# Reordering the start of the NSA stage: the gate tail, the first query projection and the first attention fronts

A Trainium2 kernel in Tile, reviewed for correctness before it was run.

## The reference

~~~python
import jax, jax.numpy as jnp
from jax import lax
import numpy as np
D_MODEL = 1024
BATCH = 1
SEQ = 512
DEPTH = 2
N_A_LAYERS = DEPTH // 2
N_B_LAYERS = DEPTH - N_A_LAYERS
D_FF = 2816
EPS = 1e-6
NEG = -1e30
M_HEADS = 8
M_DV = D_MODEL // M_HEADS
M_DQK = M_DV // 2
M_CHUNK = 64
N_QH = 16
N_KVH = 4
HEAD_DIM = 64
CMP_BLOCK = 32
CMP_STRIDE = 16
CMP_HIDDEN = 256
SEL_BLOCK = 64
SEL_TOPK = 16
WINDOW = 512
Q_BLOCK = 64
FORCE_SCORE = 1e4
kernel_name = "yoco_mlstm_nsa_macaron"
def rmsnorm(x, g):
    xf = x.astype(jnp.float32)
    y = xf * lax.rsqrt(jnp.mean(xf * xf, axis=-1, keepdims=True) + EPS)
    return (y * g.astype(jnp.float32)).astype(x.dtype)
def swiglu(h, w_in, w_out):
    a, b = jnp.split(h @ w_in, 2, axis=-1)
    return (jax.nn.silu(a) * b) @ w_out
def masked_softmax(s, mask):
    s = jnp.where(mask, s.astype(jnp.float32), NEG)
    e = jnp.where(mask, jnp.exp(s - jnp.max(s, axis=-1, keepdims=True)), 0.0)
    z = jnp.sum(e, axis=-1, keepdims=True)
    return e / jnp.where(z > 0, z, 1.0)
def mlstm_mixer(h, w_in, b_if, g_head, w_out):
    B, T, _ = h.shape
    H, L = M_HEADS, M_CHUNK
    NC = T // L
    qk_w, v_w = H * M_DQK, H * M_DV
    proj = h @ w_in
    q, k, v, ig, fg, og = jnp.split(
        proj, [qk_w, 2 * qk_w, 2 * qk_w + v_w, 2 * qk_w + v_w + H, 2 * qk_w + v_w + 2 * H], axis=-1)
    def to_chunks(a, d):
        return a.astype(jnp.float32).reshape(B, NC, L, H, d).transpose(0, 3, 1, 2, 4)
    q = to_chunks(q, M_DQK) * (M_DQK ** -0.5)
    k = to_chunks(k, M_DQK)
    v = to_chunks(v, M_DV)
    bif = b_if.astype(jnp.float32)
    log_i = to_chunks(ig, 1)[..., 0] + bif[0][:, None, None]
    log_f = jax.nn.log_sigmoid(to_chunks(fg, 1)[..., 0] + bif[1][:, None, None])
    b = jnp.cumsum(log_f, axis=-1)
    g_tot = b[..., -1]
    a = g_tot[..., None] - b + log_i
    m_loc = jnp.max(a, axis=-1)
    w_loc = jnp.exp(a - m_loc[..., None])
    C_loc = jnp.einsum('bhcl,bhclk,bhclv->bhckv', w_loc, k, v)
    n_loc = jnp.einsum('bhcl,bhclk->bhck', w_loc, k)
    def step(carry, inp):
        C, n, m = carry
        g, Cl, nl, ml = inp
        m_new = jnp.maximum(g + m, ml)
        s_old = jnp.exp(g + m - m_new)
        s_new = jnp.exp(ml - m_new)
        C_new = s_old[..., None, None] * C + s_new[..., None, None] * Cl
        n_new = s_old[..., None] * n + s_new[..., None] * nl
        return (C_new, n_new, m_new), (C, n, m)
    init = (jnp.zeros((B, H, M_DQK, M_DV), jnp.float32),
            jnp.zeros((B, H, M_DQK), jnp.float32),
            jnp.zeros((B, H), jnp.float32))
    xs = (jnp.moveaxis(g_tot, 2, 0), jnp.moveaxis(C_loc, 2, 0),
          jnp.moveaxis(n_loc, 2, 0), jnp.moveaxis(m_loc, 2, 0))
    _, (C_prev, n_prev, m_prev) = lax.scan(step, init, xs)
    C_prev = jnp.moveaxis(C_prev, 0, 2)
    n_prev = jnp.moveaxis(n_prev, 0, 2)
    m_prev = jnp.moveaxis(m_prev, 0, 2)
    causal = jnp.tril(jnp.ones((L, L), bool))
    D = jnp.where(causal, b[..., :, None] - b[..., None, :] + log_i[..., None, :], -jnp.inf)
    inter = b + m_prev[..., None]
    m_t = jnp.maximum(inter, jnp.max(D, axis=-1))
    W = jnp.exp(D - m_t[..., None]) * jnp.einsum('bhctk,bhcsk->bhcts', q, k)
    s_inter = jnp.exp(inter - m_t)
    num = (s_inter[..., None] * jnp.einsum('bhctk,bhckv->bhctv', q, C_prev)
           + jnp.einsum('bhcts,bhcsv->bhctv', W, v))
    den = s_inter * jnp.einsum('bhctk,bhck->bhct', q, n_prev) + jnp.sum(W, axis=-1)
    h_out = num / jnp.maximum(jnp.abs(den), jnp.exp(-m_t))[..., None]
    h_out = h_out.astype(h.dtype).transpose(0, 2, 3, 1, 4).reshape(B, T, H, M_DV)
    h_out = rmsnorm(h_out, g_head).reshape(B, T, H * M_DV)
    return (h_out * jax.nn.sigmoid(og)) @ w_out
def nsa_shared_kv(s, kv_norm, kv_w, cmp_pe, cmp_w1, cmp_w2, k_norm):
    B, T, _ = s.shape
    n_cmp = (T - CMP_BLOCK) // CMP_STRIDE + 1
    kv = rmsnorm(s, kv_norm) @ kv_w
    kc, vc, ks, vs, kw, vw = [a.reshape(B, T, N_KVH, HEAD_DIM) for a in jnp.split(kv, 6, axis=-1)]
    idx = jnp.arange(n_cmp)[:, None] * CMP_STRIDE + jnp.arange(CMP_BLOCK)[None, :]
    def compress(a, pe, w1, w2):
        blk = a[:, idx] + pe[:, None, :]
        flat = blk.transpose(0, 1, 3, 2, 4).reshape(B, n_cmp, N_KVH, CMP_BLOCK * HEAD_DIM)
        return jax.nn.silu(flat @ w1) @ w2
    k_cmp = rmsnorm(compress(kc, cmp_pe[0], cmp_w1[0], cmp_w2[0]), k_norm[0])
    v_cmp = compress(vc, cmp_pe[1], cmp_w1[1], cmp_w2[1])
    ks = rmsnorm(ks, k_norm[1])
    kw = rmsnorm(kw, k_norm[2])
    return (k_cmp, v_cmp, ks, vs, kw, vw)
def cmp_sel_overlap(n_cmp, n_sel):
    c0 = jnp.arange(n_cmp) * CMP_STRIDE
    s0 = jnp.arange(n_sel) * SEL_BLOCK
    ov = (c0[:, None] < s0[None, :] + SEL_BLOCK) & (c0[:, None] + CMP_BLOCK > s0[None, :])
    return ov.astype(jnp.float32)
def nsa_mixer(h, kv, w_in, q_norm, w_out):
    k_cmp, v_cmp, k_sel, v_sel, k_win, v_win = kv
    B, T, _ = h.shape
    G = N_QH // N_KVH
    n_cmp = k_cmp.shape[1]
    n_sel = T // SEL_BLOCK
    top = min(SEL_TOPK, n_sel)
    proj = h @ w_in
    q = proj[..., :N_QH * HEAD_DIM].reshape(B, T, N_KVH, G, HEAD_DIM)
    q = rmsnorm(q, q_norm) * (HEAD_DIM ** -0.5)
    gates = jax.nn.sigmoid(proj[..., N_QH * HEAD_DIM:].astype(jnp.float32)).reshape(B, T, 3, N_KVH, G)
    overlap = cmp_sel_overlap(n_cmp, n_sel)
    cmp_end = jnp.arange(n_cmp) * CMP_STRIDE + CMP_BLOCK - 1
    sel_id = jnp.arange(n_sel)
    ks_blk = k_sel.reshape(B, n_sel, SEL_BLOCK, N_KVH, HEAD_DIM).transpose(0, 3, 1, 2, 4)
    vs_blk = v_sel.reshape(B, n_sel, SEL_BLOCK, N_KVH, HEAD_DIM).transpose(0, 3, 1, 2, 4)
    kw_pad = jnp.pad(k_win, ((0, 0), (WINDOW, 0), (0, 0), (0, 0)))
    vw_pad = jnp.pad(v_win, ((0, 0), (WINDOW, 0), (0, 0), (0, 0)))
    b_ix = jnp.arange(B)[:, None, None, None]
    h_ix = jnp.arange(N_KVH)[None, None, :, None]
    dt = v_sel.dtype
    def block(qb):
        s0 = qb * Q_BLOCK
        t = s0 + jnp.arange(Q_BLOCK)
        qq = lax.dynamic_slice_in_dim(q, s0, Q_BLOCK, axis=1)
        gb = lax.dynamic_slice_in_dim(gates, s0, Q_BLOCK, axis=1).astype(dt)
        s_c = jnp.einsum('bqhgd,bchd->bqhgc', qq, k_cmp)
        p_c = masked_softmax(s_c, (cmp_end[None, :] <= t[:, None])[None, :, None, None, :])
        o_c = jnp.einsum('bqhgc,bchd->bqhgd', p_c.astype(dt), v_cmp)
        imp = jnp.einsum('bqhgc,cj->bqhj', p_c, overlap)
        valid = (sel_id[None, :] * SEL_BLOCK <= t[:, None])
        cur = (t // SEL_BLOCK)[:, None]
        forced = (sel_id[None, :] == 0) | (sel_id[None, :] == cur) | (sel_id[None, :] == cur - 1)
        score = jnp.where((forced & valid)[None, :, None, :], FORCE_SCORE,
                          jnp.where(valid[None, :, None, :], imp, -1.0))
        val, idx = lax.top_k(score, top)
        k_g = ks_blk[b_ix, h_ix, idx]
        v_g = vs_blk[b_ix, h_ix, idx]
        pos = idx[..., None] * SEL_BLOCK + jnp.arange(SEL_BLOCK)
        m_s = (pos <= t[None, :, None, None, None]) & (val >= 0)[..., None]
        s_s = jnp.einsum('bqhgd,bqhksd->bqhgks', qq, k_g).reshape(B, Q_BLOCK, N_KVH, G, top * SEL_BLOCK)
        p_s = masked_softmax(s_s, m_s.reshape(B, Q_BLOCK, N_KVH, 1, top * SEL_BLOCK))
        o_s = jnp.einsum('bqhgn,bqhnd->bqhgd', p_s.astype(dt),
                         v_g.reshape(B, Q_BLOCK, N_KVH, top * SEL_BLOCK, HEAD_DIM))
        k_w = lax.dynamic_slice_in_dim(kw_pad, s0, WINDOW + Q_BLOCK, axis=1)
        v_w = lax.dynamic_slice_in_dim(vw_pad, s0, WINDOW + Q_BLOCK, axis=1)
        kpos = s0 - WINDOW + jnp.arange(WINDOW + Q_BLOCK)
        m_w = (kpos[None, :] <= t[:, None]) & (kpos[None, :] > t[:, None] - WINDOW) & (kpos[None, :] >= 0)
        s_w = jnp.einsum('bqhgd,bkhd->bqhgk', qq, k_w)
        p_w = masked_softmax(s_w, m_w[None, :, None, None, :])
        o_w = jnp.einsum('bqhgk,bkhd->bqhgd', p_w.astype(dt), v_w)
        return (gb[:, :, 0, :, :, None] * o_c + gb[:, :, 1, :, :, None] * o_s
                + gb[:, :, 2, :, :, None] * o_w)
    o = lax.map(block, jnp.arange(T // Q_BLOCK))
    o = jnp.moveaxis(o, 0, 1).reshape(B, T, N_QH * HEAD_DIM)
    return o @ w_out
def setup_inputs(seed: int = 0) -> dict:
    key = jax.random.key(seed)
    k = jax.random.split(key, 20)
    f32 = jnp.float32
    def w(kk, shape, fan_in):
        return jax.random.normal(kk, shape, f32) * fan_in ** -0.5
    def gain(kk, shape):
        return 1.0 + 0.02 * jax.random.normal(kk, shape, f32)
    a_in = 2 * M_HEADS * M_DQK + M_HEADS * M_DV + 2 * M_HEADS + D_MODEL
    b_in = N_QH * HEAD_DIM + 3 * N_QH
    nb = jax.random.normal(k[6], (N_A_LAYERS, 2, M_HEADS), f32)
    return {
        "x": jax.random.normal(k[0], (BATCH, SEQ, D_MODEL), f32),
        "ffn_norm": gain(k[1], (DEPTH, 2, D_MODEL)),
        "ffn_w_in": w(k[2], (DEPTH, 2, D_MODEL, 2 * D_FF), D_MODEL),
        "ffn_w_out": w(k[3], (DEPTH, 2, D_FF, D_MODEL), D_FF),
        "mix_norm": gain(k[4], (DEPTH, D_MODEL)),
        "a_w_in": w(k[5], (N_A_LAYERS, D_MODEL, a_in), D_MODEL),
        "a_b_if": jnp.stack([-1.0 + 0.1 * nb[:, 0], 3.0 + 0.5 * nb[:, 1]], axis=1),
        "a_g_head": gain(k[7], (N_A_LAYERS, M_HEADS, M_DV)),
        "a_w_out": w(k[8], (N_A_LAYERS, M_HEADS * M_DV, D_MODEL), M_HEADS * M_DV),
        "kv_norm": gain(k[9], (D_MODEL,)),
        "kv_w": w(k[10], (D_MODEL, 6 * N_KVH * HEAD_DIM), D_MODEL),
        "cmp_pe": 0.02 * jax.random.normal(k[11], (2, CMP_BLOCK, HEAD_DIM), f32),
        "cmp_w1": w(k[12], (2, CMP_BLOCK * HEAD_DIM, CMP_HIDDEN), CMP_BLOCK * HEAD_DIM),
        "cmp_w2": w(k[13], (2, CMP_HIDDEN, HEAD_DIM), CMP_HIDDEN),
        "k_norm": gain(k[14], (3, HEAD_DIM)),
        "b_w_in": w(k[15], (N_B_LAYERS, D_MODEL, b_in), D_MODEL),
        "b_q_norm": gain(k[16], (N_B_LAYERS, HEAD_DIM)),
        "b_w_out": w(k[17], (N_B_LAYERS, N_QH * HEAD_DIM, D_MODEL), N_QH * HEAD_DIM),
    }
def reference(x, ffn_norm, ffn_w_in, ffn_w_out, mix_norm, a_w_in, a_b_if, a_g_head, a_w_out,
              kv_norm, kv_w, cmp_pe, cmp_w1, cmp_w2, k_norm, b_w_in, b_q_norm, b_w_out):
    h = x
    kv = None
    for layer in range(DEPTH):
        h = h + 0.5 * swiglu(rmsnorm(h, ffn_norm[layer, 0]), ffn_w_in[layer, 0], ffn_w_out[layer, 0])
        hn = rmsnorm(h, mix_norm[layer])
        if layer < N_A_LAYERS:
            h = h + mlstm_mixer(hn, a_w_in[layer], a_b_if[layer], a_g_head[layer], a_w_out[layer])
        else:
            j = layer - N_A_LAYERS
            h = h + nsa_mixer(hn, kv, b_w_in[j], b_q_norm[j], b_w_out[j])
        h = h + 0.5 * swiglu(rmsnorm(h, ffn_norm[layer, 1]), ffn_w_in[layer, 1], ffn_w_out[layer, 1])
        if layer == N_A_LAYERS - 1:
            kv = nsa_shared_kv(h, kv_norm, kv_w, cmp_pe, cmp_w1, cmp_w2, k_norm)
    return h
_drawn_inputs = setup_inputs
def setup_inputs(seed=0):
    import zlib
    import numpy as np
    out = dict(_drawn_inputs(seed))
    spreads = {}
    factors = {'ffn_norm': 3.202,
     'a_g_head': 5.597,
     'kv_norm': 8.0,
     'cmp_pe': 8.0,
     'k_norm': 8.0,
     'b_q_norm': 8.0}
    for name, (base, spread) in spreads.items():
        noise = np.random.default_rng([zlib.crc32(name.encode()), seed]).standard_normal(out[name].shape)
        drawn = base * np.exp(spread * noise) if base else spread * noise
        out[name] = __import__('jax').numpy.asarray(drawn.astype(out[name].dtype))
    for name, factor in factors.items():
        out[name] = (out[name] * factor).astype(out[name].dtype)
    return out
~~~

## The kernel before

This version passed the check below.

Parts that the change does not touch are left out, as marked.

~~~python
from collections import deque
from contextlib import ExitStack
from itertools import chain
import numpy as np
import concourse.bass as bass
import concourse.tile as tile
from concourse import mybir
F32 = mybir.dt.float32
F32R = mybir.dt.float32r
BF16 = mybir.dt.bfloat16
I32 = mybir.dt.int32
AF = mybir.ActivationFunctionType
ALU = mybir.AluOpType
AX = mybir.AxisListType
PSUM = bass.MemoryType.PSUM
P = 128
T = 512
D = 1024
KB = D // P
FF = 2816
FB = FF // P
BIG = 7
THIRDS = ((0, 8), (8, 15), (15, 22))
H = 8
EPS = 1e-6
NEG = -1e30
NTB = T // P
QH, KVH, HD = 16, 4, 64
CW = 32
NCMP = 31
BANK = ((0, 0), (1, 0), (2, 0), (1, 384))
SEG = tuple(512 * b + c for b, c in BANK)
G_FFN, G_MIX, G_KV, G_HEAD, G_K, G_Q, G_PE, G_BIF, G_N = 0, 32, 48, 56, 64, 67, 68, 100, 101
C_ID, C_CAUS, C_CAUST, C_CMP, C_BD, C_BD2, C_MASKG, C_SEL, C_N = 0, 128, 256, 384, 512, 640, 642, 644, 652
def run(gen):
    for _ in gen:
        pass
# ... lines 38 to 62 left out
class Net:
    def __init__(self, ctx, tc, a, order=None):
        self.tc, self.nc, self.a, self.ctx = tc, tc.nc, a, ctx
        pool = lambda name, **k: ctx.enter_context(tc.tile_pool(name=name, **k))
# ... lines 67 to 74 left out
    def load_weight(self):
# ... lines 76 to 84 left out
        raw = self.wp.tile([P, 1024], F32, name="wraw", tag="wraw", bufs=2)
# ... lines 86 to 89 left out
        hi = self.wp.tile([P, 1024], F32R, name="whi", tag="whi")
        lo = self.wp.tile([P, 1024], F32R, name="wlo", tag="wlo")
# ... lines 92 to 116 left out
    def setup(self):
        nc, a, c = self.nc, self.a, self.const
        self.h = [self.hp.tile([P, T], F32, name=f"h{b}") for b in range(KB)]
        self.g = c.tile([P, G_N], F32, name="gains")
        nc.sync.dma_start(self.g, a["gains"])
        self.cst = c.tile([P, C_N], F32, name="cst")
# ... lines 123 to 129 left out
        self.ones = c.tile([P, P], F32, name="ones")
        nc.vector.memset(self.ones, 1.0)
        nc.scalar.activation(c.tile([P, 1], F32, name="warm"), self.ones[:, :1], AF.Copy)
    def norm_in(self, gcol, ssq=True, loaded=False):
        nc = self.nc
        x, acc = [], []
        if ssq:
            acc = [self.sp.tile([P, T], F32, name=f"ssq{i}", tag=f"ssq{i}") for i in range(2)]
        def parts(b):
            hi = self.xp.tile([P, T], F32R, name="xhi", tag="xhi")
            lo = self.xp.tile([P, T], F32R, name="xlo", tag="xlo")
# ... lines 141 to 144 left out
        def squares(b):
# ... lines 146 to 148 left out
            else:
                sq = self.sp.tile([P, T], F32, name="sq", tag="sq", bufs=2)
# ... lines 151 to 162 left out
    def rsqrt(self, pool, out, v, tag):
        nc = self.nc
        TS, STT = nc.vector.tensor_scalar, nc.vector.scalar_tensor_tensor
        t = pool.tile([P, out.shape[1]], F32, name="rq", tag=tag, bufs=2)
# ... lines 167 to 173 left out
    def rstd_columns(self, acc, cp):
        for tb in range(NTB):
            self.mm(cp[:, tb:tb + 1], acc[:, tb * P:(tb + 1) * P], self.ones[:, :1], True, True)
        v = self.sp.tile([P, NTB], F32, name="rv", tag="rv")
        self.nc.vector.tensor_scalar(v, cp[:, :NTB], 1.0 / D, EPS, op0=ALU.mult, op1=ALU.add)
        rc = self.sp.tile([P, NTB], F32, name="rc", tag="rc")
        self.rsqrt(self.sp, rc, v, "rt")
        return rc, v
    def rstd_rows(self, rc, ps):
        for tb in range(NTB):
            self.mm(ps[:, tb * P:(tb + 1) * P], rc[:, tb:tb + 1].to_broadcast([P, P]), self.ident, True, True)
        r = self.sp.tile([P, T], F32, name="r", tag="r")
        self.nc.scalar.copy(r, ps)
        return r
    def head_scale(self, pool, cv, sq, var, n):
# ... lines 189 to 191 left out
        cs = pool.tile([P, NTB, 2], F32, name="cs", tag="cs", bufs=2)
        nc.vector.scalar_tensor_tensor(cs, var[:, :, None].to_broadcast([P, NTB, 2]), n * EPS, cv, op0=ALU.mult, op1=ALU.add)
        c = pool.tile([P, NTB, 2], F32, name="c", tag="c", bufs=KB)
# ... lines 195 to 197 left out
    def ffn(self, i, r=None):
        nc, tc = self.nc, self.tc
        with ExitStack() as ctx:
            pp = ctx.enter_context(tc.tile_pool(name=f"fps{i}", bufs=6, space=PSUM, reuse_waits="tile"))
            gp = ctx.enter_context(tc.tile_pool(name=f"fg{i}", bufs=8, reuse_waits="tile"))
            nc.vector.memset(gp.tile([P, 96], F32, name="home", tag="home", bufs=1)[:, :1], 0.0)
            x, ssq = self.norm_in(G_FFN + i * KB, r is None, i == 0)
            ps_mm = lambda: pp.tile([P, T], F32, name="pmm", tag="mm")
            def gate(pa, pb):
                t = gp.tile([P, T], F32, name="ft", tag="ft", bufs=2)
                u = gp.tile([P, T], F32, name="fu", tag="fu", bufs=2)
# ... lines 209 to 212 left out
                hi = gp.tile([P, T], F32R, name="ghi", tag="ghi")
                lo = gp.tile([P, T], F32R, name="glo", tag="glo")
                self.split(t, hi, lo)
                gs.append((hi, lo))
            for k0, k1 in THIRDS:
                gs, late = [], []
                for p in range(k0, k1):
# ... lines 220 to 222 left out
                    if p == 0:
                        order.sort()
                    for n, (k, j) in enumerate(order):
                        if p == 1 and n == KB and r is None:
                            r = self.rstd_rows(rc, ps_mm())
# ... lines 228 to 248 left out
    def mlstm(self):
        nc, tc = self.nc, self.tc
        TT, STT, TS = nc.vector.tensor_tensor, nc.vector.scalar_tensor_tensor, nc.vector.tensor_scalar
        with ExitStack() as ctx:
            pp = ctx.enter_context(tc.tile_pool(name="mps", bufs=1, space=PSUM, reuse_waits="tile"))
            mp = ctx.enter_context(tc.tile_pool(name="ms", bufs=1, reuse_waits="tile"))
            ps_mm = lambda: pp.tile([P, T], F32, name="pmm", tag="mm", bufs=2)
            ps_nm = lambda: pp.tile([P, T], F32, name="pnm", tag="nm", bufs=1)
            row = lambda n, tag, bufs=1: mp.tile([H, T], F32, name=n, tag=tag, bufs=bufs)
            x, ssq = self.norm_in(G_MIX)
            sel = mp.tile([P, H], F32R, name="sel")
            nc.scalar.activation(sel, self.cst[:, C_SEL:C_SEL + H], AF.Copy)
            pick = lambda h: sel[:, h:h + 1].to_broadcast([P, P])
            hot = mp.tile([P, 168], F32R, name="hot")
            nc.scalar.activation(hot, self.cst[:, C_ID:C_ID + 1].to_broadcast([P, 168]), AF.Copy, scale=0.0)
            nc.scalar.activation(hot[:, 39:40], self.ones[:, :1], AF.Copy)
            def pair(name, src):
                t = mp.tile([P, T], F32R, name=name, tag="rows", bufs=2)
# ... lines 267 to 271 left out
            pg = pp.tile([P, T], F32, name="pg", tag="S", bufs=3)
# ... lines 273 to 276 left out
            def gates():
                rows = mp.tile([40, T], F32, name="rows", tag="tmp", bufs=3)
# ... lines 279 to 284 left out
                gt = mp.tile([P, NTB, 40], F32, name="gt")
# ... lines 286 to 289 left out
                t1, t2, t3 = (mp.tile([P, NTB, H], F32, name=n) for n in ("t1", "t2", "t3"))
# ... lines 291 to 307 left out
                F, M = (row(n, "big", BIG) for n in ("F", "M"))
                one = lambda a: self.ones[a:a + H, :1].to_broadcast([H, T])
                um = mp.tile([40, T], F32, name="um", tag="tmp", bufs=3)
# ... lines 311 to 321 left out
                uc = mp.tile([P, NTB, H], F32, name="uc")
                nc.scalar.copy(uc, up[:, :, :H])
                e2 = mp.tile([P, NTB, H], F32, name="e2")
                nc.scalar.activation(e2, up[:, :, 32:], AF.Exp, scale=-2.0)
                gated.extend((uc, e2))
            def project_qk(half):
                for j in range(2):
                    for kind in range(2):
# ... lines 330 to 334 left out
                        s = mp.tile([P, T], F32, name="qks", tag="tmp", bufs=3)
# ... lines 336 to 339 left out
                        for e in range(2):
                            a, b = slice(64 * e, 64 * e + 64), slice(64 - 64 * e, 128 - 64 * e)
                            if kind == 0:
                                hi, lo = (mp.tile([P, T], F32R, name=n, tag="q", bufs=8) for n in ("qh", "ql"))
# ... lines 344 to 347 left out
                            else:
                                t = mp.tile([P, T], F32R, name="kk", tag="k", bufs=4)
                                self.split(s[a], t[a], t[b])
                                qk[1, 4 * half + 2 * j + e] = t
            def project_v(half):
                ps = [pp.tile([P, T], F32, name="vps", tag="S", bufs=3) for _ in range(3)] + [ps_mm()]
# ... lines 354 to 361 left out
                for tb in range(NTB):
                    hi = mp.tile([P, T], F32R, name="vh", tag="v", bufs=8)
                    lo = mp.tile([P, T], F32R, name="vl", tag="v", bufs=8)
# ... lines 365 to 367 left out
            def project_og(half):
                for m in range(4 * half, 4 * half + 4):
# ... lines 370 to 374 left out
                    s = mp.tile([P, T], F32, name="sig", tag="sig", bufs=8)
                    TT(s, ps, r, op=ALU.mult)
                    sig[m] = s
            def decay(h):
                nm = ps_nm()
                self.mm(nm, pick(h), nM, True, True)
                E = mp.tile([P, 1280], F32, name="E", tag="big", bufs=BIG)
                dg = mp.tile([P, NTB, P], F32, name="dg", tag="tmp", bufs=3)
# ... lines 383 to 390 left out
            def heads(half):
                first = 4 * half
                E, sums = decay(first), []
                d = dm[half] = pp.tile([P, T], F32, name="dm", tag="dm", bufs=1)
                def total(row, src, last, *tags):
                    hi, lo = (self.sp.tile([P, T], F32R, name=n, tag=t, bufs=k) for n, (t, k) in zip(("th", "tl"), tags))
# ... lines 397 to 403 left out
                for h in range(first, first + 4):
                    q, k = qk[0, h], qk[1, h]
                    S = [pp.tile([P, T], F32, name="S", tag="S", bufs=3) for _ in range(3)]
# ... lines 407 to 414 left out
                    hi = mp.tile([P, 1280], F32R, name="Wh", tag="big", bufs=BIG)
                    lo = mp.tile([P, 1280], F32R, name="Wl", tag="big", bufs=BIG)
# ... lines 417 to 423 left out
                    pn = pp.tile([P, T], F32, name="pn", tag="pn", bufs=1)
# ... lines 425 to 431 left out
                    n = mp.tile([P, T], F32, name="num", tag="num", bufs=5)
                    nc.scalar.copy(n, pn)
                    sq = mp.tile([P, T], F32, name="sqn", tag="tmp", bufs=3)
# ... lines 435 to 439 left out
                    E = nE
# ... lines 441 to 443 left out
            def finish(half):
                d = dm[half]
                s = mp.tile([40, T], F32, name="ds", tag="tmp", bufs=3)
# ... lines 447 to 450 left out
                dc = mp.tile([P, NTB, H], F32, name="dc", tag="dc", bufs=2)
                cf = mp.tile([P, NTB, H], F32, name="cf", tag="cf", bufs=2)
# ... lines 453 to 463 left out
                for h in range(4 * half, 4 * half + 4):
# ... lines 465 to 469 left out
                    hi = self.xp.tile([P, T], F32R, name="yhi", tag="xhi")
                    lo = self.xp.tile([P, T], F32R, name="ylo", tag="xlo")
# ... lines 472 to 490 left out
            for n in (4, 10, 8, 8):
                next(g)
                for _ in range(n):
                    next(rest)
            run(g)
            nM, uc, e2 = gated
            run(rest)
            def sigmoids(half):
                for m in range(4 * half, 4 * half + 4):
                    tc.keep_in_program_order(nc.scalar.activation(sig[m], sig[m], AF.Sigmoid))
            rest = chain(project_og(0), project_qk(1))
            weave(heads(0), rest, 1.45)
            run(rest)
            sigmoids(0)
            weave(project_v(1), finish(0), 0.25)
# ... lines 506 to 508 left out
            weave(finish(1), rest, 5)
            run(rest)
            run(project_out(1))
    def kv(self):
        nc, tc = self.nc, self.tc
        TT, STT, TS = nc.vector.tensor_tensor, nc.vector.scalar_tensor_tensor, nc.vector.tensor_scalar
        kvp = self.ctx.enter_context(tc.tile_pool(name="kv", bufs=1, reuse_waits="tile"))
        self.K = [kvp.tile([P, 2, T], F32R, name=f"K{h}") for h in range(KVH)]
        self.V = [kvp.tile([P, 2 * KVH, 2 * HD], F32R, name=f"V{tb}") for tb in range(NTB)]
        self.KC = kvp.tile([P, KVH, CW], F32R, name="KC")
        self.VC = kvp.tile([P, KVH, 2, 2 * HD], F32R, name="VC")
        late = ExitStack()
        lp = late.enter_context(tc.tile_pool(name="cs", bufs=1, side="right", reuse_waits="tile"))
        lpp = late.enter_context(tc.tile_pool(name="cps", bufs=1, side="right", space=PSUM, reuse_waits="tile"))
        aux = lambda shape: lpp.tile(shape, F32, name="paux", tag="aux", bufs=2)
        A = [lp.tile([P, KVH, T], F32, name=f"A{kind}") for kind in range(2)]
        def compress():
            n = KVH * NCMP
            for kind in range(2):
                av = A[kind].rearrange("p h (c s) -> p s h c", s=16)
                for half in range(2):
                    F = lp.tile([P, 8, KVH, NCMP], F32, name="F", tag="F", bufs=1)
# ... lines 531 to 533 left out
                    Fh = lp.tile([P, 8, n], F32R, name="Fh", tag="Fh", bufs=1)
                    Fl = lp.tile([P, 8, n], F32R, name="Fl", tag="Fl", bufs=1)
# ... lines 536 to 546 left out
                hid = lp.tile([P, 256], F32, name="hid", tag="hid")
# ... lines 548 to 554 left out
                ht = lp.tile([P, 2, KVH, rep, CW], F32, name="ht", tag="F")
# ... lines 556 to 559 left out
                hh = lp.tile([P, 2, KVH, rep * CW], F32R, name="hh", tag="Fh")
                hl = lp.tile([P, 2, KVH, rep * CW], F32R, name="hl", tag="Fl")
# ... lines 562 to 564 left out
                if kind == 0:
# ... lines 566 to 570 left out
                    sq, f, kn = (lp.tile([P, P], F32, name=nm, tag=nm) for nm in ("csq", "cf", "ckn"))
# ... lines 572 to 578 left out
                    kh = lp.tile([P, P], F32R, name="ckh", tag="ckh")
                    nc.scalar.activation(kh, kn, AF.Copy)
                    KC = self.KC.rearrange("p h c -> p (h c)")
# ... lines 582 to 584 left out
                else:
# ... lines 586 to 591 left out
                    vm = lp.tile([64, KVH, 2, HD], F32, name="vm", tag="F")
                    TT(vm, vp[:, :, None, :].to_broadcast([64, KVH, 2, HD]),
                       self.cst[:64, C_MASKG:C_MASKG + 2][:, None, :, None].to_broadcast([64, KVH, 2, HD]), op=ALU.mult)
                    for i in range(2):
                        V = self.VC[64 * i:64 * i + 64]
# ... lines 597 to 600 left out
        with ExitStack() as ctx:
            pp = ctx.enter_context(tc.tile_pool(name="kps", bufs=1, space=PSUM, reuse_waits="tile"))
            mp = ctx.enter_context(tc.tile_pool(name="ks", bufs=1, reuse_waits="tile"))
            ps_mm = lambda: pp.tile([P, T], F32, name="pmm", tag="mm", bufs=6)
            x, ssq = self.norm_in(G_KV)
            def take(b, ps):
# ... lines 607 to 613 left out
                sq = mp.tile([P, T], F32, name="ksq", tag="ksq", bufs=2)
                nc.scalar.activation(sq, ps, AF.Square)
                f = self.head_scale(mp, aux([P, NTB, 2]), sq, var, HD)
                fb = mp.tile([P, NTB, 2, HD], F32, name="kfb", tag="ksq", bufs=2)
# ... lines 618 to 622 left out
                kn = mp.tile([P, T], F32, name="kn", tag="kn", bufs=2)
                nc.scalar.copy(kn, fp)
                STT(kn, ps, self.g[:, G_K + 1 + br:G_K + 2 + br], kn, op0=ALU.mult, op1=ALU.mult)
                for j in range(2):
                    K = self.K[2 * (b % 2) + j]
# ... lines 628 to 653 left out
            for t in held:
                run(t)
            for tb in range(NTB):
                pv = ps4[tb].rearrange("p (h d) -> p h d", d=HD)
                V = self.V[tb]
# ... lines 659 to 661 left out
    def nsa(self):
        nc, tc = self.nc, self.tc
        TT, STT, TS = nc.vector.tensor_tensor, nc.vector.scalar_tensor_tensor, nc.vector.tensor_scalar
        with ExitStack() as ctx:
            pp = ctx.enter_context(tc.tile_pool(name="nps", bufs=1, space=PSUM, reuse_waits="tile"))
            mp = ctx.enter_context(tc.tile_pool(name="ns", bufs=1, reuse_waits="tile"))
            ps_mm = lambda: pp.tile([P, T], F32, name="pmm", tag="S", bufs=5)
            ps_t = lambda: pp.tile([P, T], F32, name="pt", tag="pt", bufs=2)
            ps_s = lambda: pp.tile([P, T], F32, name="S", tag="S", bufs=5)
            x, ssq = self.norm_in(G_MIX + KB)
            identb = mp.tile([P, P], BF16, name="identb")
            nc.gpsimd.tensor_copy(identb, self.ident)
            causb = mp.tile([P, 2, P], BF16, name="causb")
            nc.gpsimd.tensor_copy(causb, self.cst[:, C_CAUS:C_CAUS + P][:, None, :].to_broadcast([P, 2, P]))
            cmpb = mp.tile([P, NTB, 2, CW], BF16, name="cmpb")
            nc.gpsimd.tensor_copy(cmpb, self.cst[:, C_CMP:C_CMP + P].rearrange("p (t c) -> p t c", t=NTB)[:, :, None, :]
                                  .to_broadcast([P, NTB, 2, CW]))
            Q, c, o, y, cw = {}, {}, {}, {}, {}
            gq = self.g[:, G_Q:G_Q + 1]
            def project_q(b):
                w = self.weight("n_q", b)
                ps = ps_mm()
                for k in range(KB):
                    self.mm3(ps, self.strip(w, k), x[k], k == 0, k == KB - 1)
                    yield
                sq = self.sp.tile([P, T], F32, name="qsq", tag="sq", bufs=2)
                nc.scalar.activation(sq, ps, AF.Square)
                qs = self.sp.tile([P, T], F32, name="qs", tag=f"ssq{b % 2}")
                nc.scalar.activation(qs, ps, AF.Copy, scale=gq)
                for j in range(2):
                    s, e = slice(64 * j, 64 * j + 64), slice(64 - 64 * j, 128 - 64 * j)
                    hi = mp.tile([P, T], F32R, name="qh", tag="q", bufs=8)
                    lo = mp.tile([P, T], F32R, name="ql", tag="q", bufs=8)
                    nc.scalar.activation(hi[s], qs[s], AF.Copy)
                    TT(lo[s], qs[s], hi[s].bitcast(F32), op=ALU.subtract)
                    for t in (hi, lo):
                        nc.sync.dma_start(t[e].bitcast(F32), t[s].bitcast(F32))
                    Q[2 * b + j] = (hi, lo)
                cv = ps_t()[:, :2 * NTB].rearrange("p (t h) -> p t h", t=NTB)
                c[b] = self.head_scale(mp, cv, sq, var, HD)
                yield
            def gates():
                n = 3 * QH
                w = self.weight("n_gate")
                pg = ps_mm()
                for k in range(KB):
                    self.mm3(pg[:n], self.strip(w, k), x[k], k == 0, k == KB - 1)
                    yield
                sg = self.sp.tile([P, T], F32, name="sg", tag="sq", bufs=2)
                TT(sg[:n], pg[:n], r[:n], op=ALU.mult)
                nc.scalar.activation(sg[:n], sg[:n], AF.Sigmoid)
                gt = ps_t()[:, :NTB * n].rearrange("p (t g) -> p t g", t=NTB)
                for tb in range(NTB):
                    nc.tensor.transpose(gt[:, tb, :], sg[:n, tb * P:(tb + 1) * P], self.ident[:n, :n])
                nc.scalar.copy(gate, gt)
                yield
            def compressed(b):
                yield lambda: b < qdone[0]
                Sc = ps_s()[:, :NTB * 2 * CW].rearrange("p (t h c) -> p t h c", t=NTB, h=2)
                for tb in range(NTB):
                    for j in range(2):
                        for part in range(2):
                            self.mm(Sc[:, tb, j, :], Q[2 * b + j][part][:, tb * P:(tb + 1) * P], self.KC[:, b // 2, :],
                                    tb + j + part == 0, False)
                fl = lambda t: t.rearrange("p t h c -> p (t h c)")
                self.mm(fl(Sc), identb, fl(cmpb), False, True)
                yield lambda: True
                st = lambda n: mp.tile([P, NTB, 2], F32, name=n, tag=n, bufs=2)
                nx, z, rz = st("cnx"), st("cz"), st("crz")
                bc = lambda t: t[:, :, :, None].to_broadcast([P, NTB, 2, CW])
                nc.vector.tensor_reduce(nx, Sc, AX.X, ALU.max, negate=True)
                TS(nx, nx, 1e29, None, op0=ALU.min)
                p = mp.tile([P, NTB, 2, CW], F32, name="cp", tag="cp", bufs=2)
                TT(p, Sc, bc(nx), op=ALU.add)
                nc.gpsimd.tensor_tensor(p, p, bc(c[b]), op=ALU.mult)
                nc.scalar.activation(p, p, AF.Exp)
                nc.vector.tensor_reduce(z, p, AX.X, ALU.add)
                TS(z, z, 1e-30, None, op0=ALU.max)
                nc.vector.reciprocal(rz, z)
                TT(rz, rz, gate[:, :, 2 * b:2 * b + 2], op=ALU.mult)
                nc.gpsimd.tensor_tensor(p, p, bc(rz), op=ALU.mult)
                yield lambda: started[0] >= 2 * b - 2
                pt = ps_t()
                for tb in range(NTB):
                    nc.tensor.transpose(pt[:64, tb * P:(tb + 1) * P], p[:, tb].rearrange("p h c -> p (h c)"), self.ident)
                t = cw[b] = mp.tile([P, T], F32R, name="ct", tag="ct", bufs=2)
                self.split(pt[:64], t[:64], t[64:])
            ROW = (0, 128, 384, 768)
            def head(h):
                b, g, j = h // 2, h // 4, h % 2
                qq = Q[h]
                pr = [None, None]
                def weights(tb, brs):
                    n, m = (tb + 1) * P, len(brs)
                    for br in brs:
                        if pr[br] is None:
                            pr[br] = mp.tile([P, 1280], F32, name="pr", tag="pr", bufs=4)
                    ts, bs = slice(tb * P, n), slice(brs[0], brs[-1] + 1)
                    S = ps_s().rearrange("p (b n) -> p b n", b=m)
                    for part in range(2):
                        self.mm(S[:, :, :n], qq[part][:, ts], self.K[g][:, bs, :n], part == 0, False)
                    self.mm(S[:, :, ts], identb, causb[:, bs, :], False, True)
                    small = lambda name: mp.tile([P, 2], F32, name=name, tag=name, bufs=8)
                    nx, z, rz = small("nx"), small("z"), small("rz")
                    cc = c[b][:, tb, j:j + 1]
                    nc.vector.tensor_reduce(nx[:, :m], S[:, :, :n], AX.X, ALU.max, negate=True)
                    nc.scalar.activation(nx[:, :m], nx[:, :m], AF.Copy, scale=cc)
                    for i, br in enumerate(brs):
                        s = pr[br][:, ROW[tb]:ROW[tb] + n]
                        nc.scalar.activation(s, S[:, i, :n], AF.Exp, bias=nx[:, i:i + 1], scale=cc, accum_out=z[:, i:i + 1])
                    nc.vector.reciprocal(rz[:, :m], z[:, :m])
                    for i, br in enumerate(brs):
                        s = pr[br][:, ROW[tb]:ROW[tb] + n]
                        gi = QH * (1 + br) + h
                        nc.gpsimd.tensor_scalar(s, s, rz[:, i:i + 1], gate[:, tb, gi:gi + 1], op0=ALU.mult, op1=ALU.mult)
                def front():
                    for tb, brs in ((3, (0,)), (3, (1,)), (2, (0,)), (2, (1,)), (1, (0, 1)), (0, (0, 1))):
                        yield lambda: h // 2 < qdone[0] and all(read[br] >= h - 1 for br in brs)
                        weights(tb, brs)
                def back():
                    po = pp.tile([P, T], F32, name="po", tag="o", bufs=1)
                    self.mm(po, self.VC[:, g, j, :], cw[b], True, False)
                    groups = (((0, 2), (1, 2)), ((0, 1), (0, 3)), ((1, 1), (1, 3)), ((0, 0),), ((1, 0),))
                    held, left = deque(), [4, 4]
                    started[0] += 1
                    def apply(group, at, hi, lo):
                        for (br, sb), c0 in zip(group, at):
                            n = T - sb * P
                            for part in (hi, lo):
                                self.mm(po[:, sb * P:], self.V[sb][:, br * KVH + g, :], part[:, c0:c0 + n], False,
                                        group is groups[-1] and part is lo)
                    for group in groups:
                        pt = ps_t()
                        at, col = [], 0
                        for br, sb in group:
                            at.append(col)
                            for tb in range(sb, NTB):
                                nc.tensor.transpose(pt[:, col:col + P], pr[br][:, ROW[tb] + sb * P:ROW[tb] + sb * P + P], self.ident)
                                col += P
                        hi = mp.tile([P, T], F32R, name="pth", tag="pth", bufs=3)
                        lo = mp.tile([P, T], F32R, name="ptl", tag="ptl", bufs=3)
                        self.split(pt[:, :col], hi[:, :col], lo[:, :col])
                        if len(held) == 2:
                            apply(*held.popleft())
                        held.append((group, at, hi, lo))
                        for br in range(2):
                            left[br] -= sum(g_[0] == br for g_ in group)
                            if left[br] == 0:
                                read[br] += 1
                        yield
                    while held:
                        apply(*held.popleft())
                    if j == 0:
                        o[b] = mp.tile([P, T], F32, name="o", tag="o", bufs=8)
                    t = self.sp.tile([HD, T], F32, name="ot", tag="sq", bufs=2)
                    nc.scalar.copy(t, po[HD:])
                    TT(o[b][64 * j:64 * j + 64], po[:HD], t, op=ALU.add)
                    yield
                return front(), back()
            def project_out(half):
                for k in range(4 * half, 4 * half + 4):
                    hi = self.xp.tile([P, T], F32R, name="ohi", tag="xhi")
                    lo = self.xp.tile([P, T], F32R, name="olo", tag="xlo")
                    self.split(o[k], hi, lo)
                    y[k] = (hi, lo)
                for m2 in range(4):
                    w = self.weight("n_out", half, m2)
                    for j in range(2):
                        ps = ps_mm()
                        for k in range(4):
                            self.mm3(ps, self.strip(w, 4 * j + k), y[4 * half + k], k == 0, k == 3)
                            yield
                        hh = self.h[2 * m2 + j]
                        TT(hh, ps, hh, op=ALU.add)
            def fills():
                for b in range(2, KB):
                    q = project_q(b)
                    for _ in range(KB):
                        next(q)
                        yield lambda: True
                    yield lambda: fronted[0] >= 2 * b - 2
                    run(q)
                    qdone[0] = b + 1
                for _ in out0:
                    yield lambda: True
            def all_fronts():
                for h in range(QH):
                    f, backs[h] = head(h)
                    if h == 0 or h % 2 and h + 1 < QH:
                        if h:
                            for _ in range(4):
                                yield next(f)
                        late = compressed((h + 1) // 2)
                        for _ in range(2):
                            yield next(late)
                        may = next(late)
                    if h % 2 == 0:
                        for _ in range(4):
                            yield next(f)
                        yield may
                        run(late)
                    yield from f
                    fronted[0] = h + 1
            q0, backs, out0 = project_q(0), {}, project_out(0)
            read, started, fronted, qdone = [0, 0], [0], [0], [1]
            for _ in range(KB):
                next(q0)
            rc, var = self.rstd_columns(ssq, ps_t())
            gate = mp.tile([P, NTB, 3 * QH], F32, name="gate")
            g = gates()
            for _ in range(KB):
                next(g)
            r = self.rstd_rows(rc, ps_t())
            run(g)
            run(q0)
            front = Steps(all_fronts())
            q1 = project_q(1)
            for _ in q1:
                front.step()
            qdone[0] = 2
            fill = Steps(fills())
            for h in range(QH):
                while fronted[0] <= h:
                    if not front.step():
                        assert fill.step()
                for _ in backs[h]:
                    fill.steps(0.9)
                    front.steps(2.5)
            while fill.step():
                pass
            assert fill.may is None
            run(project_out(1))
    def store(self):
        for b in range(KB):
            (self.nc.sync if b % 2 else self.nc.scalar).dma_start(self.a["out"][b * P:(b + 1) * P, :], self.h[b])
STAGES = ("ffn0", "mlstm", "ffn1", "kv", "ffn2", "nsa", "ffn3")
def trace(tc, a, order, stages):
    with ExitStack() as ctx:
        net = Net(ctx, tc, a, order)
        net.setup()
        behind, r = iter(()), None
        for s in stages:
            if s.startswith("ffn"):
                f = net.ffn(int(s[3]), r)
                weave(behind, f, 2.5)
                run(f)
                behind, r = iter(()), None
            elif s == "kv":
                behind, r = net.kv()
            else:
                getattr(net, s)()
        net.store()
        return net.asked
def body(tc, a, stages=STAGES):
    trace(tc, a, trace(Dry(), Dry(), None, stages), stages)
def blocks(w):
    k, m = w.shape
    return np.ascontiguousarray(w.reshape(k // P, P, m // P, P).transpose(2, 1, 0, 3))
def columns(w):
    k, m = w.shape
    return np.ascontiguousarray(w.reshape(k // P, P, m).transpose(1, 0, 2))
def halves(w):
    w = w.reshape(2, 4, P, 4, 2, P).transpose(0, 3, 2, 4, 1, 5)
    return np.ascontiguousarray(w).reshape(2, 4, P, KB, P)
def constants():
    c = np.zeros((P, C_N), np.float32)
    i = np.arange(P)
    c[:, C_ID:C_ID + P] = np.eye(P)
    c[:, C_CAUS:C_CAUS + P] = np.where(i[None, :] <= i[:, None], 0.0, NEG)
    c[:, C_CAUST:C_CAUST + P] = np.where(i[:, None] <= i[None, :], 0.0, NEG)
    t = i[:, None, None] + P * np.arange(NTB)[None, :, None]
    cc = np.arange(CW)[None, None, :]
    c[:, C_CMP:C_CMP + P] = np.where((16 * cc + 31 <= t) & (cc < NCMP), 0.0, NEG).reshape(P, P)
    c[:, C_BD:C_BD + P] = i[:, None] // 64 == i[None, :] // 64
    c[:, C_BD2:C_BD2 + 2] = i[:, None] // 64 == np.arange(2)[None, :]
    c[:, C_MASKG:C_MASKG + 2] = i[:, None] // 32 == np.arange(2)[None, :]
    for part in range(2):
        c[32 * part:32 * part + H, C_SEL:C_SEL + H] = np.eye(H)
    return c
def layout(inputs):
    f = {k: np.asarray(v) for k, v in inputs.items()}
    d = {"xT": np.ascontiguousarray(f["x"][0].T), "consts": constants()}
    g = np.zeros((P, G_N), np.float32)
    cols = lambda v: v.reshape(-1, P).T
    g[:, G_FFN:G_FFN + 32] = cols(f["ffn_norm"])
    g[:, G_MIX:G_MIX + 16] = cols(f["mix_norm"])
    g[:, G_KV:G_KV + 8] = cols(f["kv_norm"])
    g[:, G_HEAD:G_HEAD + 8] = cols(f["a_g_head"])
    for j in range(3):
        g[:, G_K + j] = np.tile(f["k_norm"][j], 2)
    g[:, G_Q] = np.tile(f["b_q_norm"][0], 2)
    g[:, G_PE:G_PE + 16] = cols(f["cmp_pe"][0])
    g[:, G_PE + 16:G_PE + 32] = cols(f["cmp_pe"][1])
    for j in range(2):
        g[32 * j:32 * j + H, G_BIF] = f["a_b_if"][0][j]
    d["gains"] = g
    wi, wo = f["ffn_w_in"].reshape(4, D, 2 * FF), f["ffn_w_out"].reshape(4, FF, D)
    d["ffn_in"] = np.stack([blocks(w) for w in wi])
    d["ffn_out"] = np.stack([blocks(w) for w in wo])
    w = f["a_w_in"][0]
    d["m_qk"] = blocks(w[:, :D])
    d["m_v"] = np.ascontiguousarray(w[:, D:2 * D].reshape(4, 2, P, 2, T).transpose(3, 0, 2, 1, 4))
    gate = np.zeros((D, 40), np.float32)
    gate[:, :H] = w[:, 2 * D:2 * D + H]
    gate[:, 32:32 + H] = w[:, 2 * D + H:2 * D + 2 * H]
    d["m_gate"] = columns(gate)
    d["m_og"] = blocks(w[:, 2 * D + 2 * H:])
    d["m_out"] = halves(f["a_w_out"][0])
    w = f["kv_w"]
    kc, vc, ks, vs, kw, vw = np.split(w, 6, axis=1)
    d["kv_t"] = blocks(np.concatenate([kc, vc, ks, kw], 1))
    d["kv_v"] = np.ascontiguousarray(np.concatenate([vs, vw], 1).reshape(4, 2, P, T).transpose(0, 2, 1, 3))
    d["c_w1"] = np.stack([columns(w) for w in f["cmp_w1"]])
    d["c_w2k"] = columns(np.concatenate([f["cmp_w2"][0]] * 2, 1))
    d["c_w2v"] = columns(f["cmp_w2"][1])
    w = f["b_w_in"][0]
    d["n_q"] = blocks(w[:, :D])
    d["n_gate"] = columns(w[:, D:])
    d["n_out"] = halves(f["b_w_out"][0])
    return d
def kernel(**inputs):
    import concourse.bacc as bacc
    from concourse.bass_utils import run_bass_kernel_spmd
    nc = bacc.Bacc("TRN2", target_bir_lowering=False, num_devices=1)
    arrays = layout(inputs)
    a = {n: nc.dram_tensor(f"in_{n}", v.shape, F32, kind="ExternalInput").ap() for n, v in arrays.items()}
    a["out"] = nc.dram_tensor("out_0_dram", (D, T), F32, kind="ExternalOutput").ap()
    with tile.TileContext(nc) as tc:
        body(tc, a)
    r = run_bass_kernel_spmd(nc, [{f"in_{n}": v for n, v in arrays.items()}], core_ids=[0])
    return np.ascontiguousarray(r.results[0]["out_0_dram"].T)[None]
~~~

## The change

The start of `nsa` is rearranged so that the first query block finishes as soon as its matmuls and the gate matmuls are issued. The row form of the norm scale and the gate tail (scaling, sigmoid, four transposes, copy into `gate`) come later. The gate tail is placed inside the second query projection, so that its vector and scalar work and its transposes overlap with matmuls. The first attention steps can then start earlier, with the tensor engine kept busy.

~~~diff
--- before.py
+++ after.py
@@ -870,15 +870,15 @@
             gate = mp.tile([P, NTB, 3 * QH], F32, name="gate")
             g = gates()
             for _ in range(KB):
                 next(g)
+            run(q0)
             r = self.rstd_rows(rc, ps_t())
-            run(g)
-            run(q0)
             front = Steps(all_fronts())
-            q1 = project_q(1)
-            for _ in q1:
+            for n, _ in enumerate(project_q(1)):
                 front.step()
+                if n == 2:
+                    run(g)
             qdone[0] = 2
             fill = Steps(fills())
             for h in range(QH):
                 while fronted[0] <= h:
~~~

## The check

The check is the build for the chip, then a run in the instruction-level simulator with its race detector on. The run must end, and the outputs must be finite and agree with the reference within bounds. The ways it can end:

A. it passes
B. a data race: two accesses to the same memory (SBUF, PSUM or DRAM) that nothing orders, a PSUM bank conflict among them
C. a semaphore race: a wait that different increments can meet, or an increment or clear that is not ordered with a wait and can change what the wait sees
D. deadlock or hang: instructions wait on each other for ever, whether the build finds the cycle, the simulator stops, or the run times out
E. NaN or inf turns up in an output or on the way
F. wrong values: finite, but they differ from the reference by more than the check allows
G. a read of memory that was never written or still holds another tile's data, or an access out of bounds
H. the build refuses the kernel: no space, an operand or instruction that the hardware rules do not allow, or a check of the builder such as low-precision accumulation
I. the chip stops the program with an error

## The review, before the run

**What moved.** `run(q0)` now precedes `rstd_rows`. `run(g)` moved from before `Steps(all_fronts())` into the loop over `project_q(1)`, after `front.step()` at `n == 2`. The resumed part of `gates()` holds the only write of `gate`: `nc.scalar.copy(gate, gt)`. Every reader of `gate` must therefore be traced after that point, because Tile derives its dependencies from program order.

**Who reads `gate`, and when (the doubtful place).** The first work in `all_fronts()` is `compressed(0)`.
- Its first yield is `lambda: b < qdone[0]`. This is 0 < 1, so it does not block.
- The next segment allocates `Sc`, issues its matmuls and yields `lambda: True`.
- Then `may = next(late)` runs the softmax with no yield in between. That softmax contains `TT(rz, rz, gate[:, :, 2 * b:2 * b + 2], op=ALU.mult)`.
- Control returns only at the following `yield next(f)`, which is the third yield of `all_fronts()`.

`Steps` is not shown, so both plausible forms need counting.
- If the constructor fetches the first condition, step 1 (n=0) emits `Sc` and step 2 (n=1) reads `gate`. Step 3 (n=2) runs `weights(3, (0,))`, whose `nc.gpsimd.tensor_scalar(..., gate[:, tb, gi:gi + 1], ...)` reads it again. `run(g)` comes only after that.
- If the first step fetches the condition, n=0 does nothing, n=1 emits `Sc`, and n=2 reads `gate` inside `front.step()`. That is still ahead of `run(g)` in the same trip.

Both counts place at least one read before the only write. No condition can delay it: the two gating lambdas are true, and `started[0] >= 2 * b - 2` is consulted only after the read.

`gate` is a fresh `mp` tile with no memset, so no RAW edge can exist. The later copy becomes a write after a read. The read meets a tile that has no data, in space that is either never written or left by an earlier pool. The old order ran `run(g)` before `front` was built, which protected this.

**Checked and found safe.**
- `Q[0]` and `c[0]`: `run(q0)` precedes the first front step, and `var` comes from `rstd_columns` before it.
- `r`: `gates()` uses it at `TT(sg[:n], pg[:n], r[:n])`. It is assigned before the loop, so the closure is bound.
- `ssq0`, `ssq1`: `qs` of blocks 0 and 1 reuses the tags after `norm_in` and `rstd_columns` have read the accumulators in program order.
- PSUM tag `S`, 5 slots: `pg` now lives longer. With the `ps` of `q1`, `Sc` and one `weights` tile, that makes 4 live tiles.
- PSUM tag `pt`, 2 slots: each tile is read soon after it is written (columns, `cv`, rows, `gt`). No cycle is seen.
- `sp` tag `sq`, 2 slots: the order becomes `qsq` of block 0, `sg`, `qsq` of block 1. Each is consumed locally.
- `project_q(1)` yields 9 times, so `n == 2` is reached and `g` does finish.
- Weight order (`n_q 0`, `n_gate`, `n_q 1`) is unchanged, so the order recorded by the dry trace still holds.
- PSUM accumulation: `pg` completes all eight K blocks before the pause, so its group is closed while it waits.

**How it would show.** The likely first report is a refused read of an unwritten or foreign tile. If such a read were let through, NaN fill would pass through `rz` and `p` into the output. A builder refusal is also possible, since Tile assigns a slot at the first write.

Least trust: `if n == 2: run(g)` placed after `front.step()`.

Chances: A 4%, B 2%, C 1%, D 3%, E 7%, F 3%, G 70%, H 9%, I 1%.

Forecast: G

## The result

The version read memory that it had not written, or went out of bounds.

~~~text
RuntimeError: Attempt to read data for sbuf tensor gate_10426 (id: 1466) accessed memory that's potentially conflicting with
  - ft_9992 (line 207, 
~~~

## The repair

A later version passed the same check. Against the failing version:

~~~diff
--- before.py
+++ after.py
@@ -869,21 +869,21 @@
             rc, var = self.rstd_columns(ssq, ps_t())
             gate = mp.tile([P, NTB, 3 * QH], F32, name="gate")
             g = gates()
             for _ in range(KB):
                 next(g)
             run(q0)
             r = self.rstd_rows(rc, ps_t())
             front = Steps(all_fronts())
             for n, _ in enumerate(project_q(1)):
+                if n == 1:
+                    run(g)
                 front.step()
-                if n == 2:
-                    run(g)
             qdone[0] = 2
             fill = Steps(fills())
             for h in range(QH):
                 while fronted[0] <= h:
                     if not front.step():
                         assert fill.step()
                 for _ in backs[h]:
                     fill.steps(0.9)
                     front.steps(2.5)
~~~

## Why

**The fault.** `gate` has one write in the whole stage, `nc.scalar.copy(gate, gt)`, in the tail of `gates()`. That tail runs only at `run(g)`. The change moved `run(g)` from before `Steps(all_fronts())` to after `front.step()` in the trip `n == 2` of the `project_q(1)` loop. Reads of `gate` are issued before that point.

**The count.** Follow the generator `all_fronts()` for `h == 0`, one advance at a time.
1. The first advance yields the condition `b < qdone[0]`, which is 0 < 1.
2. The second issues the `Sc` matmuls and yields `lambda: True`.
3. The third runs `may = next(late)`. With no yield in between, this issues the whole softmax of `compressed(0)`, including `TT(rz, rz, gate[:, :, 2 * b:2 * b + 2], op=ALU.mult)`.
4. The fourth runs `weights(3, (0,))`, whose `nc.gpsimd.tensor_scalar` takes `gate[:, tb, gi:gi + 1]`.

`Steps` is left out above, so two counts stand. If it takes the first advance when built, trip `n == 1` issues the third advance and trip `n == 2` the fourth, both before `run(g)`. If it does not, trip `n == 2` issues the third advance, still ahead of `run(g)` in the same trip. Either way a read of `gate` comes before its only write. No condition holds it back: the first two are true, and the `started[0]` condition is yielded only after the read.

**The message.** `gate` comes fresh from the pool `mp` and has no memset. With no earlier write, no dependency can order the read after the copy. The copy becomes a later write that follows the read. The tool reports a read for `gate_10426` in memory that is "potentially conflicting with" `ft_9992`, line 207. The margins of the omitted lines place line 207 at `t = gp.tile([P, T], F32, name="ft", tag="ft", bufs=2)` in `ffn`. So, by that report, the bytes still belonged to an earlier FFN stage's tile when `gate` was read.

**The repair.** It moves `run(g)` ahead of `front.step()` and from trip `n == 2` to `n == 1`. Before that point at most one `front.step()` has run, in trip 0. Under the first count that step issued only `Sc`; under the second it issued nothing. The third advance therefore comes after the write in both counts, and the read gets a real producer. This is a cure: the values read are now the computed gates, and no check is relaxed.

Both parts of the move fit. Under the first count, placing `run(g)` before the step at `n == 2` would still be too late, because the third advance already happened at `n == 1`. Under the second count the swap of lines alone would be enough. That alternative was not run.

The other half of the change, `run(q0)` before `rstd_rows`, stays as it was in the repaired version, which passed. It has nothing to do with the fault. Pausing `gates()` after its matmuls is also kept, and is harmless by itself.

**Not settled.** The message as printed is cut off and does not name the reading instruction. It may be the `TT` of `compressed(0)` or, under the first count, the `tensor_scalar` of `weights`. Stage order makes `ffn2` the likely owner of `ft_9992`, but the message does not say so. How a tile read before its first write comes to have an address is also not shown.

## On a chip

It would do harm: nothing places the copy into `gate` before the read, so the first compressed block (heads 0 and 1) would be scaled by whatever bytes lay there, and under one of the two counts a part of head 0 as well. The likely outcome is wrong attention output with no error raised. This rests on the code and the tool message; nothing was run on a chip.

## The review in hindsight

The review found the fault and chose the right letter. The deciding step was to list the readers of `gate` and notice that `may = next(late)` "runs the softmax with no yield in between", so the gate multiplication belongs to the third advance of `all_fronts()`.

With `Steps` not printed, it counted both plausible forms and showed that each puts a read before `run(g)`. The repair agrees with that analysis, since it keeps `run(q0)` in its new place and moves only `run(g)`. The review's guess that the space might be "left by an earlier pool" matches `ft_9992` in the message. No real flaw shows in the deciding argument. Its closed points on the reordered `run(q0)` and the weight order also fit the repaired version, which passed with those parts unchanged.

## What to carry to other kernels

When a change moves the resumption of a generator, list every tile it writes after the yield at which it is paused and find the first reader of each in the order the code issues instructions. Count advances, not yields that look nearby: a bare `next()` inside another generator can issue a whole block of readers without giving control back. A read issued before a tile's only write is not made to wait for that write by the framework, so the write has to come first in the order in which the code issues instructions. If a stepping helper is not visible, count under each plausible form and place the write before the earliest read of all of them.
